# A change to a kernel

A Trainium2 kernel in raw Bass. Each change is traced through the code before it is run; then its result is given, and at the end why.

## The inputs

From the reference program:

~~~python
D_MODEL = 1024
BATCH = 1
SEQ = 512
DEPTH = 2
N_A_LAYERS = DEPTH // 2
N_B_LAYERS = DEPTH - N_A_LAYERS
SSM_EXPAND = 2
D_INNER = SSM_EXPAND * D_MODEL
SSM_HEAD_DIM = 64
SSM_HEADS = D_INNER // SSM_HEAD_DIM
SSM_GROUPS = 4
SSM_STATE = 128
CONV_WIDTH = 4
CHUNK = 256
CONV_DIM = D_INNER + 2 * SSM_GROUPS * SSM_STATE
SSM_IN_DIM = D_INNER + CONV_DIM + SSM_HEADS
MLA_HEADS = 16
QK_NOPE = 64
QK_ROPE = 32
V_HEAD = 64
Q_LORA = 384
KV_LORA = 256
ROPE_BASE = 10000.0
Q_BLOCK = 128
MLA_IN_DIM = Q_LORA + MLA_HEADS * V_HEAD
EPS = 1e-6
DEPTH_2 = 1
CHUNK_2 = 128
A_WIDTH = D_MODEL
A_HEADS = 8
A_HEAD_DIM = A_WIDTH // A_HEADS
B_WIDTH = D_MODEL
B_GROUPS = 16
B_GROUP_DIM = B_WIDTH // B_GROUPS
CONV_WIDTH_2 = 3
D_FF = ((8 * D_MODEL // 3 + 127) // 128) * 128
N_IN = 2 * A_WIDTH + 3 * B_WIDTH + 2 * D_MODEL
_drawn_inputs = setup_inputs
def setup_inputs(seed=0):
    out = dict(first_inputs(seed))
    for name, value in second_inputs(seed + 1).items():
        if name != "x":
            out[name + "_2"] = value
    return out
def setup_inputs(seed=0):
    import zlib
    import numpy as np
    out = dict(_drawn_inputs(seed))
    spreads = {}
    factors = {'g_pre': 3.906,
     'ssm_conv_b': 4.161,
     'ssm_g_out': 6.064,
     'kv_g_in': 8.0,
     'kv_g_latent': 8.0,
     'mla_g_q': 8.0,
     'g_final': 82.313,
     'sgu_norm_2': 100.375,
     'sgu_b_2': 92.041,
     'ffn2_norm_2': 20.116,
     'ssm_D': 2.926,
     'ffn1_norm_2': 8.0,
     'mix_norm_2': 3.879,
     'conv_w_2': 3.138,
     'w_proj_b_2': 3.172}
    for name, (base, spread) in spreads.items():
        noise = np.random.default_rng([zlib.crc32(name.encode()), seed]).standard_normal(out[name].shape)
        drawn = base * np.exp(spread * noise) if base else spread * noise
        out[name] = __import__('jax').numpy.asarray(drawn.astype(out[name].dtype))
    for name, factor in factors.items():
        out[name] = (out[name] * factor).astype(out[name].dtype)
    return out
~~~

## The kernel

This version passes the check below. Parts that the changes do not touch are left out, as marked.

~~~python
from collections import defaultdict
from contextlib import ExitStack
import numpy as np
import concourse.bass as bass
from concourse import mybir
F32 = mybir.dt.float32
F32R = mybir.dt.float32r
BF16 = mybir.dt.bfloat16
I32 = mybir.dt.int32
ACT = mybir.ActivationFunctionType
ALU = mybir.AluOpType
AX = mybir.AxisListType
D = 1024
S = 512
KT = D // 128
EPS = 1e-6
# ... lines 17 to 26 left out
MAGIC = 12582912.0
PI = float(np.float32(np.pi)) - 2e-7
# ... lines 29 to 35 stand in the diff
        ("kv_g_in", 8), ("kv_g_latent", 2), ("g_q", 3), ("g_final", 8), ("ffn1_norm", 8), ("mix_norm", 8),
        ("sgu_norm", 8), ("conv_w2", 24), ("ffn2_norm", 8), ("final_norm", 8), ("dt_bias", 1), ("A_log", 1),
# ... lines 38 to 93 left out
def ssm_steps():
    steps, due, gates, no = [], [], [], 0
    waiting, last = [], -1
    def tile(n, early=()):
# ... lines 98 to 100 left out
        side = list(early)
# ... lines 102 to 153 left out
    tile(1, [(1, ("mix", 0, 0)), (2, ("spread", 0)), (3, ("mix", 0, 1)), (5, ("mix", 0, 2)), (6, ("mix", 0, 3))])
# ... lines 155 to 159 left out
    tile(19, [(5, ("spread", 1)), (7, ("tok", 0))])
# ... lines 161 to 204 left out
    def up(self):
        self.n += 1
        return self.h
# ... lines 208 to 210 left out
        self.met = {}
    def wait_ge(self, sem, value):
        if self.met.get(sem.name, 0) < value:
            self.met[sem.name] = value
            self.engine.wait_ge(sem, value)
class Banks:
    def __init__(self):
        self.bank, self.full, self.empty, self.before, self.top = {}, {}, {}, {}, {}
    def place(self, key, bank, full, empty):
        self.bank[key], self.full[key], self.empty[key] = bank, full, empty
        self.before[key] = self.top.get(bank)
        self.top[bank] = key
# ... lines 223 to 229 left out
class Squares:
    def __init__(self):
        self.slot, self.square, self.folded, self.gone = {}, {}, {}, {}
        self.n, self.turn, self.last = 0, 0, [None, None]
    def add(self, key):
# ... lines 235 to 243 left out
        self.folded[key] = len(self.folded) + 1
# ... lines 245 to 247 left out
def build_in(nc, dr, out, top):
    def sem(name):
        return top.enter_context(nc.semaphore(name))
    def sb(name, shape, dt=F32, stack=top, side="right"):
        return stack.enter_context(nc.sbuf_tensor(name, shape, dt, side=side))
    def low(name, shape, dt, stack):
        return sb(name, shape, dt, stack, "left")
    wr = [low(f"wr{i}", [128, 1024], F32R, top) for i in range(NS)]
    wl = [low(f"wl{i}", [128, 1024], F32R, top) for i in range(NS)]
    XR = low("XR", [128, KT, S], F32R, top)
    XL = low("XL", [128, KT, S], F32R, top)
    raw = [sb(f"raw{i}", [128, 1024]) for i in range(NR)]
    H = sb("H", [128, KT, S])
    SQ = [sb(f"SQ{i}", [128, S]) for i in range(2)]
    ACC = sb("ACC", [128, S])
    TB = sb("TB", [128, S])
    RS = sb("RS", [128, S])
    cols, nv = vec_columns()
    vec = sb("vec", [128, nv])
    ident = sb("ident", [128, 128])
    ones = sb("ones", [128, 128])
    identb = sb("identb", [128, 128], BF16)
    mneg = sb("mneg", [128, 128], BF16)
# ... lines 271 to 276 stand in the diff
    SZ = [sb(f"SZ{i}", [128, S], F32, ph) for i in range(3)]
    DW = sb("DW", [128, KT, 32], F32, ph)
    ph2 = ExitStack()
    LL = [low(f"LL{i}", [128, 2, 1664], F32, ph2) for i in range(2)]
    BC = low("BC", [128, 2, S], F32, ph2)
    tri = low("tri", [128, S], F32, ph2)
    pick = low("pick", [128, 32], F32R, ph2)
    before = low("before", [128, 128], F32, ph2)
# ... lines 285 to 314 left out
    TQ = low("TQ", [128, S], F32, ph)
    RK = low("RK", [128, S], F32, ph)
    TA = low("TA", [128, S], F32, ph)
    TS = low("TS", [128, S], F32, ph)
    OT = low("OT", [128, S], F32, ph)
# ... lines 320 to 323 left out
    ph = ExitStack()
    HRS.append(low("ffn1HR", [128, FT, S], F32R, ph))
# ... lines 326 to 331 stand in the diff
    UG = low("UG", [128, 8, S], F32, ph2)
# ... lines 333 to 346 left out
    GAS.append([low(f"ffn2GA{i}", [128, S], F32, ph) for i in range(2)])
    UPS.append([low(f"ffn2UP{i}", [128, S], F32, ph) for i in range(2)])
    ph.close()
# ... lines 350 to 355 stand in the diff
    s_raw = [sem(f"s_raw{i}") for i in range(NR)]
# ... lines 357 to 359 left out
    s_hi, s_lo, s_unit = sem("s_hi"), sem("s_lo"), sem("s_unit")
# ... lines 361 to 366 stand in the diff
    a_step, v_step, g_step = Chain(sem("s_act_step")), Chain(sem("s_dve_step")), Chain(sem("s_pool_step"))
# ... lines 368 to 378 left out
    s_craw, s_kr, s_krope, s_ckhi, s_cklo = [sem("s_" + n) for n in ("craw", "kr", "krope", "ckhi", "cklo")]
    s_cqhi, s_cqlo = sem("s_cqhi"), sem("s_cqlo")
    s_rk, s_tq, s_sg, s_sgs, s_v, s_vt = sem("s_rk"), sem("s_tq"), sem("s_sg"), sem("s_sgs"), sem("s_v"), sem("s_vt")
# ... lines 382 to 385 left out
    s_hn, s_ga, s_gs, s_up, s_hg, s_hhi, s_hlo = [sem("s_" + n) for n in ("hn", "ga", "gs", "up", "hg", "hhi", "hlo")]
    s_vg, s_vsq, s_vgn, s_ug, s_ugg = [sem("s_" + n) for n in ("vg", "vsq", "vgn", "ug", "ugg")]
    s_mt, s_g1, s_gu, s_yahi, s_yalo = [sem("s_" + n) for n in ("mt", "g1", "gu", "yahi", "yalo")]
    s_c1, s_mid, s_cwx, s_ybhi, s_yblo = [sem("s_" + n) for n in ("c1", "mid", "cwx", "ybhi", "yblo")]
    s_e, s_es, s_proj, s_mg, s_mghi, s_mglo = [sem("s_" + n) for n in ("e", "es", "proj", "mg", "mghi", "mglo")]
# ... lines 391 to 395 left out
    unit = {name: i for i, name in enumerate(seq)}
    POOL_LO = range(unit["qa", 0], unit["qb", 3] + 1)
    DVE_HI = range(unit["qa", 0], unit["mla_out", 1] + 1)
# ... lines 399 to 414 stand in the diff
        return 8 * stage + t + 1
    sizes = {"g0": 4, "g1": 4, "g2": 4, "g3": 4, "kv": 8, "ck": 2, "cq": 3, "m1": 8, "m2": 8, "mx": 8, "f2": 8,
             "fin": 7}
    accs = {n: TB if n in ("g1", "g3", "m2") else ACC for n in ("x", *sizes)}
    sq = Squares()
# ... lines 420 to 428 left out
    bk = Banks()
# ... lines 430 to 470 left out
    bk.place("spread g3", 2, (s_spread, spreads["g3"] + 1), (s_ynorm, 16))
    ring = Ring([0, 1, 2, 4])
    for n in range(4):
# ... lines 474 to 493 stand in the diff
                     (s_vt, 4 * hf + i + 1))
# ... lines 495 to 500 left out
        for kind, g, i in pieces[h + 1]:
# ... lines 502 to 532 left out
    def place_ffn(f):
        ring = Ring([0, 1, 2, 4, 5, 6, 7] if f == 0 else [1, 2, 4, 5, 6, 7, 0])
        name = f"ffn{f + 1}"
        for j in range(2 * FT):
# ... lines 537 to 552 stand in the diff
            for p in range(2):
# ... lines 554 to 558 left out
                bk.place(("spread", p), b, (s_spread, spreads[f"fin{p}"] + 1), (s_fin, KT))
    place_ffn(0)
    for hf in range(2):
# ... lines 562 to 571 stand in the diff
            bk.place(("ug", j), ring.next(), whole("mix_in", j), (s_ug, j + 1))
# ... lines 573 to 625 left out
    def _(e):
# ... lines 627 to 643 left out
        def sums(key, at=0, bank=None):
            b = "sum " + (key if bank is None else bank)
            o = opened(b) if at == 0 else PB[bk.bank[b]]
            if key == "x":
                w.wait_ge(s_const, 3)
                w.wait_ge(s_xall, 1)
            else:
                w.wait_ge(s_fold, sq.folded[key, sizes[key] - 1])
            for i in range(4):
                m = e.matmul(o[:, at + i:at + i + 1], accs[key][:, 128 * i:128 * i + 128], ones[:, 0:1], start=True,
                             stop=True)
            m.then_inc(s_sums, 1)
        def spread(key):
            o = opened("spread " + key)
            w.wait_ge(*rooted[key])
            r4 = root_of.get(key, RN)
            for i in range(4):
                m = e.transpose(o[:, 128 * i:128 * i + 128], r4[:, i:i + 1].to_broadcast([128, 128]), ident[:, :])
            m.then_inc(s_spread, 1)
        def tile_of(key, name, n, xr, xl, k=KT, ready=None, side=None):
            o = opened(key)
            r, l = take(name, n)
            for t in range(k):
                if side is not None:
                    side(t)
                if ready is not None:
                    w.wait_ge(ready[0], ready[1] + t + 1)
                c = slice(128 * t, 128 * t + 128)
                m = three(o[:, :], r[:, c], l[:, c], xr[:, t, :], xl[:, t, :], t == 0, t == k - 1)
            m.then_inc(s_unit, 1)
# ... lines 674 to 741 left out
        def first_mixer():
# ... lines 743 to 745 left out
            for what, n, *more in steps:
                if what == "tile":
                    tile_of(("p", n), "ssm_in", n, XR, XL, ready=(s_xlo, 0) if n == 32 else None,
                            side=lambda t: [ssm_side(*x) for at, x in more[1] if at == t])
# ... lines 750 to 772 left out
        def latents():
            for k in range(4):
                r, l = take("kv_down", k)
                for t in (2 * k, 2 * k + 1):
# ... lines 777 to 800 stand in the diff
                    o = opened(("v", hf, i))
                    if i == 0:
                        r, l = take("ukv_v", hf)
# ... lines 804 to 877 left out
        def attention():
# ... lines 879 to 895 left out
            for n in range(3, 8):
                o = opened(("mo", n))
                r, l = take("mla_out", n)
                for t in range(KT):
                    w.wait_ge(s_xlo, tile_x(3, t))
                    c = slice(128 * t, 128 * t + 128)
                    m = three(o[:, :], r[:, c], l[:, c], XR[:, t, :], XL[:, t, :], t == 0, t == KT - 1)
                    if n == 7 and t < KT - 1:
                        m.then_inc(s_mlo, 1)
# ... lines 905 to 925 stand in the diff
                    r, l = take(name + "_out", 3 * c + n)
# ... lines 927 to 932 left out
        def early_sums(p):
            o = opened(("sum", p))
            w.wait_ge(s_fold, sq.folded["fin", 6])
# ... lines 936 to 978 left out
        def second_mixer():
            for hf in range(2):
                for k in range(4):
# ... lines 982 to 991 stand in the diff
                            tk = slice(128 * i, 128 * i + 128)
                            e.matmul(o[:, :], XR[:, t, tk], r[:, c], start=t == 0, stop=False)
                            e.matmul(o[:, :], XR[:, t, tk], l[:, c], start=False, stop=False)
# ... lines 995 to 1021 left out
                tile_of(("mx", n), "mix_out", n, MG[:, 0], MG[:, 1], ready=(s_mglo, 0))
# ... lines 1023 to 1030 left out
    def _(e):
# ... lines 1032 to 1044 left out
        def square(key, src, gain=1.0):
# ... lines 1046 to 1057 left out
        def gate(what, n):
            if what == "cgate":
                i = conv_no[n]
                dst = YN[:, n - 16, :] if n < 32 else BC[:, (n - 32) // 4, :]
# ... lines 1062 to 1070 left out
        def side(what, *m):
            if what == "prior":
                w.wait_ge(s_cm, 1)
                e.activation(HQ[:, :], CM[:, :], ACT.Copy).then_inc(s_hq, 1)
                w.wait_ge(s_hq, 1)
                for q in range(4):
                    o = e.activation(CH[0:32, 128 * q:128 * q + 128], HQ[32 * q:32 * q + 32, :].bitcast(F32), ACT.Copy)
                o.then_inc(s_chh, 1)
            elif what == "flip":
                w.wait_ge(*bk.full["flip"])
                e.activation(CMT[:, :, :].rearrange("p a b -> p (a b)"), PB[3][:, 128:256], ACT.Copy).then_inc(c.up(), 1)
                w.wait_ge(c.h, c.n)
                e.activation(NCT[:, :, :].rearrange("p a b -> p (a b)"), CMT[:, :, :].rearrange("p a b -> p (a b)"),
                             ACT.Copy, scale=-1.0)
                e.activation(DTT[:, :, :].rearrange("p a b -> p (a b)"), PB[3][:, 0:128], ACT.Copy).then_inc(s_nct, 1)
# ... lines 1086 to 1167 left out
        def latents():
# ... lines 1169 to 1179 left out
            for i, n in enumerate(MLA_ORDER):
                hi()
                if i == 0:
                    for t in range(2):
                        w.wait_ge(s_craw, t + 1)
                        w.wait_ge(s_rot, 1)
                        e.activation(CK[:, 0, t, :], craw[t], ACT.Copy, scale=col("kv_g_latent", t)).then_inc(s_ckhi, 1)
                        square(("ck", t), craw[t])
# ... lines 1188 to 1194 stand in the diff
                    e.activation(SG[:, n - 3, :], SG[:, n - 3, :], ACT.Silu).then_inc(s_sgs, 1)
            for hf in range(2):
# ... lines 1197 to 1203 stand in the diff
            b = bk.bank["pt", h, piece - 1]
# ... lines 1205 to 1274 left out
        def second_mixer():
            for hf in range(2):
                for k in range(4 + hf):
                    hi()
# ... lines 1279 to 1285 stand in the diff
                    e.activation(SQ[i % 2][:, :], part, ACT.Square, accum_out=vs[:, i, hf:hf + 1]).then_inc(s_vsq, 1)
# ... lines 1287 to 1351 left out
    def _(e):
# ... lines 1353 to 1371 left out
        def fold(*key):
            w.wait_ge(s_sq, sq.square[key])
            acc = accs[key[0]]
            if key[1] > 1:
                w.wait_ge(s_fold, sq.folded[key[0], key[1] - 1])
            i = sq.slot[key]
            e.tensor_tensor(acc[:, :], acc[:, :], SQ[i][:, :], ALU.add).then_inc(s_fold, 1)
        def x_lo(st, t, src, gain):
            w.wait_ge(s_xhi, tile_x(st, t))
            r = XR[:, t, :].bitcast(F32)
            if gain is None:
                e.tensor_tensor(XL[:, t, :], src, r, ALU.subtract).then_inc(s_xlo, 1)
            else:
                e.scalar_tensor_tensor(out=XL[:, t, :], in0=src, scalar=gain, in1=r, op0=ALU.mult,
# ... lines 1386 to 1391 stand in the diff
            for i in range(3):
                w.wait_ge(c.h, c.n)
                e.scalar_tensor_tensor(out=SS[:, k], in0=dst[:, k], scalar=1.0, in1=dst[:, k], op0=ALU.mult,
                                       op1=ALU.mult).then_inc(c.up(), 1)
                w.wait_ge(c.h, c.n)
                e.scalar_tensor_tensor(out=SS[:, k], in0=SS[:, k], scalar=-0.5, in1=SV[:, k], op0=ALU.mult,
                                       op1=ALU.mult).then_inc(c.up(), 1)
                w.wait_ge(c.h, c.n)
                m = e.scalar_tensor_tensor(out=dst[:, k], in0=SS[:, k], scalar=1.5, in1=dst[:, k], op0=ALU.add,
                                           op1=ALU.mult)
                m.then_inc(done if i == 2 and done is not None else c.up(), 1)
        def root(key, n=D):
            w.wait_ge(*bk.full["sum " + key])
            e.tensor_scalar(SV[:, :], PB[3][:, 0:4], 1.0 / n, EPS, ALU.mult, ALU.add).then_inc(s_sv, 1)
            w.wait_ge(s_sv, taken[key])
            newton(RN, s_root)
        def row_scale(key):
            b = bk.bank["spread " + key]
            w.wait_ge(*bk.full["spread " + key])
            e.tensor_copy(RS[:, :], PB[b][:, :]).then_inc(s_rs, 1)
        def sum_of(key, n):
            w.wait_ge(*bk.full["sum " + key])
            if key != "g0":
                w.wait_ge(s_groot, rooted[key][1] - 1)
            e.tensor_scalar(GV[:, :], PB[bk.bank["sum " + key]][:, 0:4], 1.0 / n, EPS, ALU.mult, ALU.add).then_inc(s_sv, 1)
# ... lines 1417 to 1464 left out
        def side(what, *m):
            if what == "xsum":
                root("x")
            elif what == "xscale":
                row_scale("x")
            elif what == "prior":
                w.wait_ge(*bk.full["prior"])
                e.tensor_copy(prior[:, :], PB[3][:, 0:1]).then_inc(s_pv, 1)
                w.wait_ge(s_pv, 1)
                e.tensor_scalar(CM[:, :], CM[:, :], prior[:, 0:1], None, ALU.add).then_inc(s_cm, 1)
                evict(16)
                w.wait_ge(s_hq, 1)
                e.tensor_tensor(T1[:, :], CM[:, :], HQ[:, :].bitcast(F32), ALU.subtract).then_inc(c.up(), 1)
                w.wait_ge(c.h, c.n)
                for q in range(4):
                    o = e.tensor_copy(CH[32:64, 128 * q:128 * q + 128], T1[32 * q:32 * q + 32, :])
                o.then_inc(s_chl, 1)
            elif what == "mix":
                g, k = m
                n = S - 128 * k
                w.wait_ge(*bk.full["mix", g, k])
                e.tensor_tensor(CB[g % 2][:, OFF[k]:OFF[k] + n], PB[bk.bank["mix", g, k]][:, 0:n], tri[:, 0:n],
                                ALU.mult).then_inc(s_cb, 1)
            elif what == "tok":
                t = m[0]
                j, h = t % 4, 2 * t
                w.wait_ge(*bk.full["tok", t])
                w.wait_ge(s_nct, 1)
                if t >= 4:
                    w.wait_ge(s_y, t - 3)
                e.tensor_tensor(XD[:, :, j, :].rearrange("p s (a d) -> p s a d", a=2),
                                PB[bk.bank["tok", t]][:, :].rearrange("p (s a d) -> p s a d", s=4, a=2),
                                DTT[:, :, h:h + 2].unsqueeze(3).to_broadcast([128, 4, 2, 64]), ALU.mult).then_inc(s_xd, 1)
            elif what == "gfold":
                fold(f"g{m[0]}", 3)
            elif what == "gsum":
                sum_of(f"g{m[0]}", 512)
            elif what == "gscale":
                key = f"spread g{m[0]}"
                w.wait_ge(*bk.full[key])
                for t in range(4 * m[0], 4 * m[0] + 4):
                    e.scalar_tensor_tensor(out=YN[:, t, :], in0=YN[:, t, :], scalar=col("g_out", t),
                                           in1=PB[bk.bank[key]][:, :], op0=ALU.mult, op1=ALU.mult).then_inc(s_ynorm, 1)
# ... lines 1508 to 1528 left out
        def residual(stage, n, key, half=False):
# ... lines 1530 to 1640 left out
        def latents():
            for k in range(4):
# ... lines 1643 to 1645 left out
                if k == 0:
# ... lines 1647 to 1663 stand in the diff
                        w.wait_ge(s_ckhi, t + 1)
                        e.scalar_tensor_tensor(out=CK[:, 1, t, :], in0=craw[t], scalar=col("kv_g_latent", t),
                                               in1=CK[:, 0, t, :].bitcast(F32), op0=ALU.mult,
                                               op1=ALU.subtract).then_inc(s_cklo, 1)
                if i == 1:
# ... lines 1669 to 1672 left out
                    e.tensor_copy(TA[96:128, :], TB[64:96, :]).then_inc(c.up(), 1)
                if i == 2:
                    w.wait_ge(c.h, c.n)
                    e.tensor_tensor(TS[64:128, :], TA[64:128, :], RS[64:128, :], ALU.mult).then_inc(c.up(), 1)
# ... lines 1677 to 1680 left out
                    e.tensor_tensor(OT[96:128, :], PB[2][96:128, :], TS[96:128, :], ALU.mult).then_inc(s_kr, 1)
                if i == 3:
                    w.wait_ge(s_kr, 1)
                    e.tensor_tensor(KH[0][64:96, :], KH[0][64:96, :], OT[64:96, :], ALU.add)
                    e.tensor_tensor(KH[0][96:128, :], KH[0][96:128, :], OT[96:128, :], ALU.subtract).then_inc(c.up(), 1)
                    w.wait_ge(c.h, c.n)
# ... lines 1687 to 1704 stand in the diff
                    e.tensor_tensor(craw[2 + n], o[:, :], RS[:, :], ALU.mult).then_inc(s_craw, 1)
# ... lines 1706 to 1709 left out
                    if n:
                        fold("cq", n)
                else:
# ... lines 1713 to 1718 stand in the diff
                    if i < 2:
# ... lines 1720 to 1722 left out
                    w.wait_ge(*bk.full["q", g, i])
                    w.wait_ge(s_tq, 1)
# ... lines 1725 to 1729 left out
                    e.tensor_tensor(qt[96:128, :], o[64:96, :], TA[64:96, :], ALU.mult).then_inc(s_qt, 1)
# ... lines 1731 to 1733 left out
                    else:
                        e.tensor_tensor(last[64:96, :], o[96:128, :], TA[96:128, :], ALU.mult)
                        e.tensor_tensor(last[96:128, :], o[96:128, :], TQ[96:128, :], ALU.mult).then_inc(s_qt, 1)
# ... lines 1737 to 1743 stand in the diff
                            w.wait_ge(s_sc, 4 * (h - 4) + 4)
                        e.tensor_tensor(KH[h % 4][0:64, :], o[64 * p:64 * p + 64, :], RK[64 * p:64 * p + 64, :],
                                        ALU.mult).then_inc(s_kh, 1)
        def attention():
            project(-1)
            for h in range(18):
                if h < 16:
# ... lines 1751 to 1753 left out
                    for i, b, at, full in ((3, 2, 0, 1), (2, 3, 0, 3), (0, 3, 384, 3), (1, 4, 0, 4)):
                        n = 128 * (i + 1)
                        w.wait_ge(s_sc, 4 * h + full)
# ... lines 1757 to 1797 left out
        def ffn_side(f, j):
            if f == 0 and j == 0:
# ... lines 1800 to 1831 stand in the diff
                lo()
                ffn_side(f, j)
                for i in ffn_turn(f, j):
                    up, t = i % 2, i // 2
# ... lines 1836 to 1842 stand in the diff
                    e.tensor_tensor(hu, o[:, :], RS[:, :], ALU.mult).then_inc(s_up, 1)
# ... lines 1844 to 1848 left out
            for n in range(KT):
                for _ in range(3):
                    lo()
                w.wait_ge(s_hn, 8)
# ... lines 1853 to 1855 left out
        def second_mixer():
            for hf in range(2):
                for k in range(4):
# ... lines 1859 to 1868 stand in the diff
            w.wait_ge(c.h, c.n)
            e.tensor_scalar(SV[:, :], vr[:, :], 1.0 / D, EPS, ALU.mult, ALU.add).then_inc(c.up(), 1)
# ... lines 1871 to 1876 left out
            for j in range(10):
                if 1 <= j < 8:
                    lo()
                if j >= 2:
                    k = j - 2
                    o = PB[bk.bank["mt", k]]
                    g1 = G1[k % 3]
                    w.wait_ge(*bk.full["mt", k])
                    w.wait_ge(s_bias, 16)
                    e.scalar_tensor_tensor(out=g1[:, :].rearrange("p (c q) -> p c q", c=4),
                                           in0=o[:, :].rearrange("p (c q) -> p c q", c=4), scalar=col("sgu_norm", k),
                                           in1=BB[:, 128 * k:128 * k + 128].unsqueeze(1).to_broadcast([128, 4, 128]),
                                           op0=ALU.mult, op1=ALU.add).then_inc(s_g1, 1)
                    w.wait_ge(s_g1, k + 1)
                    w.wait_ge(s_ugg, k + 1)
                    e.tensor_tensor(g1[:, :], g1[:, :], UG[:, k, :], ALU.mult).then_inc(s_gu, 1)
                    w.wait_ge(s_yahi, k + 1)
# ... lines 1894 to 1900 stand in the diff
                m = e.memset(TP[i][:, S + 1:S + 2], 0.0)
            m.then_inc(c.up(), 1)
            w.wait_ge(c.h, c.n)
            for j in range(8):
# ... lines 1905 to 1907 left out
                w.wait_ge(*bk.full["c1", j])
                e.tensor_tensor(C1[:, :], PB[bk.bank["c1", j]][:, :], RS[:, :], ALU.mult).then_inc(s_c1, 1)
                lo()
                w.wait_ge(s_c1, j + 1)
                w.wait_ge(*bk.full["mid", j])
                e.tensor_tensor(mid, PB[bk.bank["mid", j]][:, :], C1[:, :], ALU.mult).then_inc(s_mid, 1)
                w.wait_ge(s_mid, j + 1)
                e.tensor_tensor(mid, mid, RS[:, :], ALU.mult).then_inc(c.up(), 1)
                w.wait_ge(c.h, c.n)
                e.tensor_scalar(cw, TP[i][:, 0:S], col("conv_w2", 3 * j), None, ALU.mult).then_inc(c.up(), 1)
# ... lines 1918 to 1929 left out
            for j in range(8):
                for p in range(2):
# ... lines 1932 to 1934 left out
                    w.wait_ge(*bk.full["e", j, p])
                    e.tensor_tensor(x, PB[bk.bank["e", j, p]][:, :], RS[:, :], ALU.mult).then_inc(s_e, 1)
                    lo()
                    w.wait_ge(*bk.full["proj", j, p])
# ... lines 1939 to 1942 left out
                e.tensor_tensor(m, m, TP[j % 2][:, 0:S], ALU.add).then_inc(s_mg, 1)
                w.wait_ge(s_mghi, j + 1)
                e.tensor_tensor(MG[:, 1, j, :], m, MG[:, 0, j, :].bitcast(F32), ALU.subtract).then_inc(s_mglo, 1)
            for n in range(8):
                lo()
# ... lines 1948 to 1953 stand in the diff
        for t in range(KT):
            x_lo(0, t, H[:, t, :], col("g_pre0", t))
# ... lines 1956 to 1962 left out
        for t in range(1, KT):
# ... lines 1964 to 1966 left out
            e.tensor_tensor(ACC[:, :], ACC[:, :], xsq[t], ALU.add).then_inc(s_xall if t == KT - 1 else c.up(), 1)
# ... lines 1968 to 1987 left out
            e.tensor_scalar(RT[:, k], PB[bk.bank["sum", p]][:, 4 + 2 * p:6 + 2 * p], 1.0 / D, EPS, ALU.mult,
                            ALU.add).then_inc(c.up(), 1)
# ... lines 1990 to 1993 left out
            e.scalar_tensor_tensor(out=SV[:, k], in0=PB[bk.bank["sum", p]][:, k], scalar=1.0 / D, in1=RT[:, k],
                                   op0=ALU.mult, op1=ALU.add).then_inc(s_sv, 1)
# ... lines 1996 to 2021 left out
    def _(e):
# ... lines 2023 to 2055 left out
        def spread_decay(h):
# ... lines 2057 to 2060 left out
            if h >= 6:
                w.wait_ge(s_ll, h - 1)
# ... lines 2063 to 2069 stand in the diff
            if key in ("g1", "g2", "g3"):
                w.wait_ge(s_spread, spreads[key])
            e.tensor_scalar(dst[:, :].bitcast(I32), GV[:, :].bitcast(I32), -0.5, float(0x5F3759DF), ALU.mult,
                            ALU.add).then_inc(c.up(), 1)
            for i in range(3):
                w.wait_ge(c.h, c.n)
                e.tensor_tensor(GW[:, :], dst[:, :], dst[:, :], ALU.mult).then_inc(c.up(), 1)
                mul(GW, GW, GV)
                w.wait_ge(c.h, c.n)
# ... lines 2079 to 2089 stand in the diff
            e.tensor_tensor(H[:, n, 256:512], H[:, n, 256:512], RS[:, 256:512], ALU.mult).then_inc(s_poolfin, 1)
def lhs_tiles(w, cols):
# ... lines 2092 to 2111 left out
    f["mla_in"] = lhs_tiles(z["mla_w_in"][0], np.arange(1408))
    up = z["kv_w_up"].reshape(256, 16, 128)
# ... lines 2114 to 2181 left out
~~~

## The check

Each version is built for the chip and then run in the instruction-level simulator with its race detector on. The run must end, and the outputs must be finite and agree with the reference within bounds. A version can fail by a data race, a semaphore race, a deadlock, NaN or inf, wrong values, a read of memory that it has not written, or a refusal by the build. The simulator fills memory that was never written with NaN and refuses most reads of bytes that still belong to an earlier tile.

## Change 1, to the kernel above

~~~diff
--- before.py
+++ after.py
@@ -29,7 +29,7 @@
 OFF = [0, 512, 896, 1152]
 POFF = [0, 128, 384, 768]
 TOFF = [0, 512, 1024, 896]
-READY = [3, 1]
+READY = [3, 3]
 POOL_OUT = [0, 1]
 MLA_ORDER = [3, 4, 5, 6, 0, 1, 2, 7, 8, 9, 10]
 VECS = [("g_pre0", 8), ("g_pre1", 8), ("conv_w", 96), ("conv_b", 24), ("ssm_D", 16), ("g_out", 16),
@@ -271,6 +271,9 @@
     SV, SS, RN, RQ, RT, RP, GV, GW, GN = [sb(n, [128, 4]) for n in ("SV", "SS", "RN", "RQ", "RT", "RP", "GV", "GW",
                                                                      "GN")]
     gain2 = sb("gain2", [128, KT])
+    QP, QV, QS, QW = [sb(n, [128, 16]) for n in ("QP", "QV", "QS", "QW")]
+    QA, QB = [sb(n, [128, 32]) for n in ("QA", "QB")]
+    QT32 = [sb(f"QT32{i}", [128, 32]) for i in range(2)]
     PB = [top.enter_context(nc.psum_tensor(f"pb{i}", [128, S], F32)) for i in range(8)]
     ph = ExitStack()
     YN = sb("YN", [128, 16, S], F32, ph)
@@ -326,6 +329,7 @@
     HLS.append(low("ffn1HL", [128, FT, S], F32R, ph))
     GAS.append([low(f"ffn1GA{i}", [128, S], F32, ph) for i in range(2)])
     UPS.append([low(f"ffn1UP{i}", [128, S], F32, ph) for i in range(2)])
+    RX = low("RX", [128, S], F32, ph)
     ph.close()
     YA = low("YA", [128, 2, 8, S], F32R, ph)
     VG = low("VG", [128, 4, 1024], F32, ph2)
@@ -350,6 +354,12 @@
     xsq = [ACC[:, :], SQ[0][:, :], SQ[1][:, :], CV[0][:, :], CV[1][:, :], TB[:, :], CB[0][:, 0:512], CB[0][:, 512:1024]]
     X, Kk, C = [SZ[1][:, 128 * i:128 * i + 128] for i in range(3)]
     cum = nc.dram_tensor("cum", (1, 4, 32, 128), F32, kind="Internal").ap()
+    row_no = {n: i for i, n in enumerate(("kv", "ck", "cq", "first", "both", "mx", "f2"))}
+    rows = nc.dram_tensor("rows", (len(row_no), 16, 32), F32, kind="Internal").ap()
+    def row_of(key):
+        return rows[row_no[key]:row_no[key] + 1].rearrange("a b c -> a (b c)").to_broadcast([128, S])
+    def columns_of(key):
+        return rows[row_no[key]].rearrange("(c q) j -> (q j) c", q=4)
     def col(name, i=0):
         at = cols[name][0] + i
         return vec[:, at:at + 1]
@@ -361,6 +371,8 @@
     s_xhi, s_xlo = sem("s_xhi"), sem("s_xlo")
     s_res = sem("s_res")
     s_sq, s_fold, s_sums, s_sv = sem("s_sq"), sem("s_fold"), sem("s_sums"), sem("s_sv")
+    s_red, s_row4, s_rowout, s_rows, s_cols = [sem("s_" + n) for n in ("red", "row4", "rowout", "rows", "cols")]
+    s_rowx = sem("s_rowx")
     s_groot, s_root, s_spread, s_rs, s_vroot = [sem("s_" + n) for n in ("groot", "root", "spread", "rs", "vroot")]
     s_const, s_warm = sem("s_const"), sem("s_warm")
     s_xsq, s_xall = sem("s_xsq"), sem("s_xall")
@@ -399,16 +411,15 @@
     steps, last_gates, tail = ssm_steps()
     convs = [x[1] for x in steps if x[0] == "conv"]
     conv_no = {n: i for i, n in enumerate(convs)}
-    spreads = {n: i for i, n in enumerate(("x", "g0", "g1", "g2", "g3", "kv", "ck", "cq", "both", "first", "mix", "f2",
-                                           "fin0", "fin1"))}
-    sums_no = {n: i + 1 for i, n in enumerate(("x", "g0", "g1", "g2", "g3", "kv", "ck", "cq", "m1", "m2", "mx", "f2",
-                                               "fin0", "fin1"))}
-    rooted = {n: (s_root, i + 1) for i, n in enumerate(("x", "kv", "first", "both", "mx", "f2", "fin0", "fin1"))}
-    rooted.update({n: (s_groot, i + 1) for i, n in enumerate(("g0", "g1", "g2", "g3", "ck", "cq"))})
-    rooted["mix"] = rooted["mx"]
-    root_of = {"both": RQ, "ck": RT, **{n: GN for n in ("g0", "g1", "g2", "g3", "cq")}}
-    taken = {n: i + 1 for i, n in enumerate(("x", "g0", "g1", "g2", "g3", "kv", "ck", "cq", "m", "m2", "mx", "f2", "fin0",
-                                            "fin1"))}
+    spreads = {n: i for i, n in enumerate(("x", "g0", "g1", "g2", "g3", "fin0", "fin1"))}
+    sums_no = {n: i + 1 for i, n in enumerate(("x", "g0", "g1", "g2", "g3", "fin0", "fin1"))}
+    rooted = {n: (s_root, i + 1) for i, n in enumerate(("x", "fin0", "fin1"))}
+    rooted.update({n: (s_groot, i + 1) for i, n in enumerate(("g0", "g1", "g2", "g3"))})
+    root_of = {n: GN for n in ("g0", "g1", "g2", "g3")}
+    taken = {n: i + 1 for i, n in enumerate(("x", "g0", "g1", "g2", "g3", "fin0", "fin1"))}
+    reduced = {n: (s_red, i + 1) for i, n in enumerate(("kv", "ck", "cq", "m1", "m2", "mx", "f2"))}
+    row_at = {n: (s_rows, 16 * i + 16) for i, n in enumerate(("kv", "ck", "cq", "both", "mx", "f2"))}
+    row_at["first"] = (s_rowx, 16)
     def whole(name, n):
         return s_unit, unit[name, n] + 1
     def tile_x(stage, t):
@@ -474,20 +485,9 @@
         bk.place(("ob", n), ring.next(), whole("ssm_out_b", 2 * n + 1), (s_res, 5 + n))
     for n in range(3):
         bk.place(("kd", n), n, whole("kv_down", 3), (s_craw, n + 1) if n < 2 else (s_kr, 1))
-    bk.place("sum kv", 3, (s_sums, sums_no["kv"]), (s_sv, taken["kv"]))
     ring = Ring([4, 5, 6, 0, 1])
     for i, n in enumerate(MLA_ORDER):
         bk.place(("mi", n), ring.next(), whole("mla_in", n), (s_craw, 3 + n) if n < 3 else (s_sg, n - 2))
-        if i == 0:
-            bk.place("spread kv", 3, (s_spread, spreads["kv"] + 1), (s_rs, 2))
-        if i == 2:
-            bk.place("sum ck", 7, (s_sums, sums_no["ck"]), (s_sv, taken["ck"]))
-        if i == 5:
-            bk.place("spread ck", 7, (s_spread, spreads["ck"] + 1), (s_rk, 1))
-        if i == 8:
-            bk.place("sum cq", 3, (s_sums, sums_no["cq"]), (s_sv, taken["cq"]))
-        if i == 10:
-            bk.place("spread cq", 3, (s_spread, spreads["cq"] + 1), (s_tq, 1))
     for hf in range(2):
         for i in range(4):
             bk.place(("v", hf, i), ring.next(), (s_v, 3 * hf + i + 1) if i < 3 else whole("ukv_v", hf),
@@ -537,16 +537,6 @@
             up, t = j % 2, j // 2
             bk.place((name, up, t), ring.next(), whole(name + "_in", FT * up + t),
                      (s_up if up else s_ga, FT * f + t + 1))
-            if f == 0 and j == 1:
-                bk.place("sum m", 3, (s_sums, sums_no["m2"]), (s_sv, taken["m2"]))
-            if f == 0 and j == READY[0]:
-                bk.place("spread both", 3, (s_spread, spreads["both"] + 1), (s_rs, 3))
-            if f == 0 and j == READY[0] + 2:
-                bk.place("spread first", 3, (s_spread, spreads["first"] + 1), (s_hn, 8))
-            if f == 1 and j == 0:
-                bk.place("sum f2", 3, (s_sums, sums_no["f2"]), (s_sv, taken["f2"]))
-            if f == 1 and j == READY[1]:
-                bk.place("spread f2", 3, (s_spread, spreads["f2"] + 1), (s_rs, 5))
         for c in range(KT if f == 0 else KT - 1):
             bk.place((name, 2, c), ring.next(), whole(name + "_out", 3 * c + 2), (s_res, 16 * (f + 1) + c + 1))
         if f == 1:
@@ -562,10 +552,6 @@
         for i in range(4):
             bk.place(("vg", hf, i), ((4, 5, 6, 7), (0, 1, 2, 4))[hf][i], whole("mix_v", 4 * hf + 3),
                      (s_vg, 4 * hf + i + 1))
-        if hf == 0:
-            bk.place("sum mx", 3, (s_sums, sums_no["mx"]), (s_sv, taken["mx"]))
-        else:
-            bk.place("spread mix", 3, (s_spread, spreads["mix"] + 1), (s_rs, 4))
     ring, mring = Ring([5, 6, 7]), Ring([0, 1, 2, 4])
     for j in range(10):
         if j < 8:
@@ -777,24 +763,11 @@
                     w.wait_ge(s_xlo, tile_x(1, t))
                     for n in range(3):
                         o = opened(("kd", n)) if t == 0 else PB[n]
-                        if t == 7 and n == 2:
-                            sums("kv")
                         c = slice(384 * (t % 2) + 128 * n, 384 * (t % 2) + 128 * n + 128)
                         m = three(o[:, :], r[:, c], l[:, c], XR[:, t, :], XL[:, t, :], t == 0, t == 7)
                 m.then_inc(s_unit, 1)
-            def side(i):
-                if i == 0:
-                    spread("kv")
-                if i == 2:
-                    sums("ck")
-                if i == 5:
-                    spread("ck")
-                if i == 8:
-                    sums("cq")
-                if i == 10:
-                    spread("cq")
-            for i, n in enumerate(MLA_ORDER):
-                tile_of(("mi", n), "mla_in", n, XR, XL, ready=(s_xlo, 16), side=lambda t: side(i) if t == 7 else None)
+            for n in MLA_ORDER:
+                tile_of(("mi", n), "mla_in", n, XR, XL, ready=(s_xlo, 16))
             w.wait_ge(s_cklo, 2)
             for hf in range(2):
                 for i in range(4):
@@ -905,21 +878,9 @@
                 m.then_inc(s_unit, 1)
         def ffn(f):
             name = f"ffn{f + 1}"
-            def side(j):
-                if f == 0 and j == 1:
-                    sums("m1", 0, "m")
-                    sums("m2", 4, "m")
-                if f == 0 and j == READY[0]:
-                    spread("both")
-                if f == 0 and j == READY[0] + 2:
-                    spread("first")
-                if f == 1 and j == 0:
-                    sums("f2")
-                if f == 1 and j == READY[1]:
-                    spread("f2")
             for j in range(2 * FT):
                 tile_of((name, j % 2, j // 2), name + "_in", FT * (j % 2) + j // 2, XR, XL,
-                        ready=(s_xlo, 32 if f == 0 else 48), side=lambda t: side(j) if t == 7 else None)
+                        ready=(s_xlo, 32 if f == 0 else 48))
             for c in range(KT if f == 0 else KT - 1):
                 o = opened((name, 2, c))
                 for n in range(3):
@@ -982,10 +943,6 @@
                     r, l = take("mix_v", 4 * hf + k)
                     for t in (2 * k, 2 * k + 1):
                         c = slice(512 * (t % 2), 512 * (t % 2) + 512)
-                        if t == 6 and hf == 0:
-                            sums("mx")
-                        if t == 6 and hf == 1:
-                            spread("mix")
                         w.wait_ge(s_xlo, tile_x(5, t))
                         for i in range(4):
                             o = opened(("vg", hf, i)) if t == 0 else PB[bk.bank["vg", hf, i]]
@@ -1188,7 +1145,7 @@
                 if n < 3:
                     w.wait_ge(s_craw, 3 + n)
                     e.activation(CQ[:, 0, n, :], craw[2 + n], ACT.Copy, scale=col("g_q", n)).then_inc(s_cqhi, 1)
-                    w.wait_ge(s_sums, sums_no["ck"])
+                    w.wait_ge(*reduced["ck"])
                     square(("cq", n), craw[2 + n])
                 else:
                     w.wait_ge(s_sg, n - 2)
@@ -1197,7 +1154,7 @@
                 hi()
                 for i in range(4):
                     w.wait_ge(*bk.full["v", hf, i])
-                    w.wait_ge(s_groot, 5)
+                    w.wait_ge(s_cols, 16)
                     e.activation(VT[:, i, 512 * hf:512 * hf + 512], PB[bk.bank["v", hf, i]][:, :], ACT.Copy,
                                  scale=RT[:, i:i + 1]).then_inc(s_vt, 1)
         def turned(h, piece, c0, c1):
@@ -1279,7 +1236,7 @@
                 for i in range(4):
                     part = VG[:, i, 512 * hf:512 * hf + 512]
                     w.wait_ge(*bk.full["vg", hf, i])
-                    w.wait_ge(*rooted["mx"])
+                    w.wait_ge(s_cols, 32)
                     e.activation(part, PB[bk.bank["vg", hf, i]][:, :], ACT.Gelu_apprx_tanh,
                                  scale=RN[:, i:i + 1]).then_inc(s_vg, 1)
                     w.wait_ge(s_vg, 4 * hf + i + 1)
@@ -1386,6 +1343,45 @@
                                        op1=ALU.subtract).then_inc(s_xlo, 1)
         def then(sem_, last):
             return sem_ if last else c.up()
+        def mean_row(key, n, scratch):
+            w.wait_ge(s_fold, sq.folded[key, sizes[key] - 1])
+            e.transpose(scratch[:, :], accs[key][:, :]).then_inc(c.up(), 1)
+            w.wait_ge(c.h, c.n)
+            e.tensor_reduce(QP[:, :], scratch[:, :].rearrange("p (b j) -> p b j", j=32), AX.X, ALU.add).then_inc(c.up(), 1)
+            w.wait_ge(c.h, c.n)
+            for q in range(4):
+                m = e.tensor_copy(scratch[0:32, 16 * q:16 * q + 16], QP[32 * q:32 * q + 32, :])
+            m.then_inc(c.up(), 1)
+            w.wait_ge(c.h, c.n)
+            e.tensor_reduce(QV[0:32, :], scratch[0:32, 0:64].rearrange("p (q b) -> p b q", q=4), AX.X,
+                            ALU.add).then_inc(s_red, 1)
+            w.wait_ge(*reduced[key])
+            if n is not None:
+                e.tensor_scalar(QV[0:32, :], QV[0:32, :], 1.0 / n, EPS, ALU.mult, ALU.add).then_inc(c.up(), 1)
+                w.wait_ge(c.h, c.n)
+        def row_root(dst):
+            e.tensor_scalar(dst[0:32, 0:16].bitcast(I32), QV[0:32, :].bitcast(I32), -0.5, float(0x5F3759DF), ALU.mult,
+                            ALU.add).then_inc(c.up(), 1)
+            for i in range(3):
+                w.wait_ge(c.h, c.n)
+                e.scalar_tensor_tensor(out=QS[0:32, :], in0=dst[0:32, 0:16], scalar=1.0, in1=dst[0:32, 0:16],
+                                       op0=ALU.mult, op1=ALU.mult).then_inc(c.up(), 1)
+                w.wait_ge(c.h, c.n)
+                e.scalar_tensor_tensor(out=QS[0:32, :], in0=QS[0:32, :], scalar=-0.5, in1=QV[0:32, :], op0=ALU.mult,
+                                       op1=ALU.mult).then_inc(c.up(), 1)
+                w.wait_ge(c.h, c.n)
+                e.scalar_tensor_tensor(out=dst[0:32, 0:16], in0=QS[0:32, :], scalar=1.5, in1=dst[0:32, 0:16],
+                                       op0=ALU.add, op1=ALU.mult).then_inc(c.up(), 1)
+            w.wait_ge(c.h, c.n)
+        def send_row(key, src):
+            k = row_no[key]
+            if k >= 2:
+                w.wait_ge(s_rowout, 16 * (k - 1))
+            e.transpose(QT32[k % 2][0:32, :], src[0:32, :]).then_inc(s_row4, 1)
+        def row_norm(key, n):
+            mean_row(key, n, SQ[0])
+            row_root(QA)
+            send_row(key, QA)
         def newton(dst, done, k=slice(0, 4)):
             e.tensor_scalar(dst[:, k].bitcast(I32), SV[:, k].bitcast(I32), -0.5, float(0x5F3759DF), ALU.mult,
                             ALU.add).then_inc(c.up(), 1)
@@ -1647,17 +1643,16 @@
                     after_residual(7, "kv", 1, "kv_g_in")
                 if k == 1:
                     fold("kv", 7)
+                    row_norm("kv", D)
                 if k == 3:
                     for i in range(6):
                         x_lo(2, i, H[:, i, :], col("g_pre1", i))
-                    root("kv")
             for t in range(6, KT):
                 x_lo(2, t, H[:, t, :], col("g_pre1", t))
             for i, n in enumerate(MLA_ORDER):
                 lo()
                 if i == 0:
-                    row_scale("kv")
-                    w.wait_ge(s_rs, 2)
+                    w.wait_ge(*row_at["kv"])
                     w.wait_ge(*whole("kv_down", 3))
                     for t in range(2):
                         e.tensor_tensor(craw[t], PB[t][:, :], RS[:, :], ALU.mult).then_inc(s_craw, 1)
@@ -1687,18 +1682,9 @@
                     for k in range(1, 4):
                         e.tensor_copy(KH[k][64:128, :], KH[0][64:128, :]).then_inc(s_krope, 1)
                 if i == 2:
-                    sum_of("ck", 256)
-                if i == 5:
-                    w.wait_ge(*bk.full["spread ck"])
-                    e.tensor_copy(RK[:, :], PB[7][:, :]).then_inc(s_rk, 1)
-                if i == 8:
-                    sum_of("cq", 384)
-                if i == 10:
-                    w.wait_ge(*bk.full["spread cq"])
-                    w.wait_ge(s_krope, 3)
-                    e.tensor_tensor(TQ[:, :], PB[3][:, :], TB[:, :], ALU.mult)
-                    e.tensor_tensor(TA[64:128, :], PB[3][64:128, :], TA[64:128, :], ALU.mult)
-                    e.tensor_copy(TS[96:128, :], PB[3][96:128, :]).then_inc(s_tq, 1)
+                    row_norm("ck", 256)
+                if i == 7:
+                    row_norm("cq", 384)
                 o = PB[bk.bank["mi", n]]
                 w.wait_ge(*bk.full["mi", n])
                 if n < 3:
@@ -1713,6 +1699,11 @@
                     e.tensor_tensor(SG[:, n - 3, :], o[:, :], RS[:, :], ALU.mult).then_inc(s_sg, 1)
             for hf in range(2):
                 lo()
+            w.wait_ge(*row_at["cq"])
+            w.wait_ge(s_krope, 3)
+            e.tensor_tensor(TQ[:, :], OT[:, :], TB[:, :], ALU.mult)
+            e.tensor_tensor(TA[64:128, :], OT[64:128, :], TA[64:128, :], ALU.mult)
+            e.tensor_copy(TS[96:128, :], OT[96:128, :]).then_inc(s_tq, 1)
         def project(h):
             for kind, g, i in pieces[h + 1]:
                 if kind == "q":
@@ -1737,7 +1728,7 @@
                 else:
                     o = PB[bk.bank["k", g, i]]
                     w.wait_ge(*bk.full["k", g, i])
-                    w.wait_ge(s_rk, 1)
+                    w.wait_ge(*row_at["ck"])
                     for p in range(2):
                         h = 4 * g + 2 * i + p
                         if h >= 4:
@@ -1800,32 +1791,28 @@
                 fold("m1", 7)
                 fold("m2", 7)
             if f == 0 and j == 1:
-                w.wait_ge(s_sums, sums_no["m2"])
-                e.tensor_scalar(SV[:, :], PB[3][:, 0:4], 1.0 / D, EPS, ALU.mult, ALU.add).then_inc(s_sv, 1)
-                w.wait_ge(s_sv, taken["m"])
-                newton(RN, s_root)
-                w.wait_ge(*rooted["first"])
-                e.tensor_tensor(RP[:, :], RN[:, :], RN[:, :], ALU.mult).then_inc(c.up(), 1)
-                w.wait_ge(c.h, c.n)
-                e.tensor_tensor(RP[:, :], RP[:, :], PB[3][:, 4:8], ALU.mult).then_inc(s_sv, 1)
-                w.wait_ge(s_sv, taken["m2"])
-                e.tensor_scalar(SV[:, :], RP[:, :], 1.0 / D, EPS, ALU.mult, ALU.add).then_inc(c.up(), 1)
-                w.wait_ge(c.h, c.n)
-                newton(RQ, None)
-                w.wait_ge(c.h, c.n)
-                e.tensor_tensor(RQ[:, :], RQ[:, :], RN[:, :], ALU.mult).then_inc(s_root, 1)
-            if f == 0 and j == READY[0]:
-                row_scale("both")
+                mean_row("m1", D, SQ[0])
+                row_root(QA)
+                send_row("first", QA)
+                e.tensor_tensor(QW[0:32, :], QA[0:32, 0:16], QA[0:32, 0:16], ALU.mult).then_inc(c.up(), 1)
+                w.wait_ge(c.h, c.n)
+                mean_row("m2", None, SQ[1])
+                e.tensor_tensor(QV[0:32, :], QV[0:32, :], QW[0:32, :], ALU.mult).then_inc(c.up(), 1)
+                w.wait_ge(c.h, c.n)
+                e.tensor_scalar(QV[0:32, :], QV[0:32, :], 1.0 / D, EPS, ALU.mult, ALU.add).then_inc(c.up(), 1)
+                w.wait_ge(c.h, c.n)
+                row_root(QB)
+                e.tensor_tensor(QB[0:32, 0:16], QB[0:32, 0:16], QA[0:32, 0:16], ALU.mult).then_inc(c.up(), 1)
+                w.wait_ge(c.h, c.n)
+                send_row("both", QB)
             if f == 0 and READY[0] + 2 <= j < READY[0] + 6:
-                w.wait_ge(*bk.full["spread first"])
+                w.wait_ge(*row_at["first"])
                 for n in (2 * (j - READY[0] - 2), 2 * (j - READY[0] - 2) + 1):
-                    e.scalar_tensor_tensor(out=H[:, n, :], in0=H[:, n, :], scalar=col("g_final", n), in1=PB[3][:, :],
+                    e.scalar_tensor_tensor(out=H[:, n, :], in0=H[:, n, :], scalar=col("g_final", n), in1=RX[:, :],
                                            op0=ALU.mult, op1=ALU.mult).then_inc(s_hn, 1)
             if f == 1 and j == 0:
                 fold("f2", 7)
-                root("f2")
-            if f == 1 and j == READY[1]:
-                row_scale("f2")
+                row_norm("f2", D)
         def ffn(f, gain):
             name = f"ffn{f + 1}"
             for j in range(2 * FT):
@@ -1836,7 +1823,7 @@
                     ga, hu = GAS[f][t % 2][:, :], UPS[f][t % 2][:, :]
                     o = PB[bk.bank[name, up, t]]
                     w.wait_ge(*bk.full[name, up, t])
-                    w.wait_ge(s_rs, 3 if f == 0 else 5)
+                    w.wait_ge(*row_at["both" if f == 0 else "f2"])
                     if not up:
                         e.tensor_tensor(ga, o[:, :], RS[:, :], ALU.mult).then_inc(s_ga, 1)
                         continue
@@ -1859,10 +1846,8 @@
                     lo()
                     if k == 0 and hf == 0:
                         fold("mx", 7)
-                    if k == 3 and hf == 0:
-                        root("mx")
-                    if k == 3 and hf == 1:
-                        row_scale("mix")
+                    if k == 1 and hf == 0:
+                        row_norm("mx", D)
             lo()
             w.wait_ge(s_vsq, 8)
             e.tensor_tensor(vr[:, :], vs[:, :, 0], vs[:, :, 1], ALU.add).then_inc(c.up(), 1)
@@ -1894,7 +1879,7 @@
                     e.tensor_tensor(YA[:, 1, k, :], g1[:, :], YA[:, 0, k, :].bitcast(F32), ALU.subtract).then_inc(s_yalo, 1)
                 if j < 8:
                     w.wait_ge(*bk.full["ug", j])
-                    w.wait_ge(s_rs, 4)
+                    w.wait_ge(*row_at["mx"])
                     e.tensor_tensor(UG[:, j, :], PB[bk.bank["ug", j]][:, :], RS[:, :], ALU.mult).then_inc(s_ug, 1)
             for i in range(2):
                 e.memset(TP[i][:, 0:1], 0.0)
@@ -1948,6 +1933,8 @@
                 residual(3, n, ("mx", n))
                 after_residual(n, "f2", 6, "ffn2_norm")
         e.memset(RQ[:, :], 0.0).then_inc(s_warm, 1)
+        for q in (QA, QB):
+            e.memset(q[:, :], 0.0).then_inc(c.up(), 1)
         for i in range(2):
             e.memset(U[i][:, 0:3], 0.0).then_inc(c.up(), 1)
         w.wait_ge(s_vec, 16)
@@ -2063,7 +2050,7 @@
             e.dma_start(DB[h % 2][:, :].rearrange("p (a b) -> p a b", a=4),
                         cum[:, :, h, :].to_broadcast([128, 4, 128])).then_inc(s_db[h % 2], 16)
         ahead = {"g0": range(4, 16), "g1": range(16, 28), "g2": range(28, 32)}
-        for key, dst in (("g0", GN), ("g1", GN), ("g2", GN), ("g3", GN), ("ck", RT), ("cq", GN)):
+        for key, dst in (("g0", GN), ("g1", GN), ("g2", GN), ("g3", GN)):
             for h in ahead.get(key, ()):
                 spread_decay(h)
             w.wait_ge(s_sv, taken[key])
@@ -2079,11 +2066,38 @@
                 e.tensor_scalar(GW[:, :], GW[:, :], -0.5, 1.5, ALU.mult, ALU.add).then_inc(c.up(), 1)
                 w.wait_ge(c.h, c.n)
                 e.tensor_tensor(dst[:, :], dst[:, :], GW[:, :], ALU.mult).then_inc(s_groot if i == 2 else c.up(), 1)
+        def row_out(key):
+            k = row_no[key]
+            w.wait_ge(s_row4, k + 1)
+            e.dma_start(rows[k], QT32[k % 2][0:16, :]).then_inc(s_rowout, 16)
+        def row_in(key, dst):
+            w.wait_ge(s_rowout, 16 * row_no[key] + 16)
+            e.dma_start(dst[:, :], row_of(key)).then_inc(row_at[key][0], 16)
+        def cols_in(key, dst):
+            with nc.allow_non_contiguous_dma(reason="a column of four from a row"):
+                e.dma_start(dst[:, :], columns_of(key)).then_inc(s_cols, 16)
+        row_out("kv")
+        row_in("kv", RS)
+        row_out("ck")
+        row_in("ck", RK)
+        cols_in("ck", RT)
+        row_out("cq")
+        row_in("cq", OT)
         for j in POOL_LO:
             w.wait_ge(s_lo, j)
             w.wait_ge(s_hi, j + 1)
             e.tensor_tensor(wl[j % NS][:, 0:width(j)], raw[j % NR][:, 0:width(j)],
                             wr[j % NS][:, 0:width(j)].bitcast(F32), ALU.subtract).then_inc(s_lo, 1)
+        row_out("first")
+        row_out("both")
+        row_in("both", RS)
+        row_in("first", RX)
+        row_out("mx")
+        w.wait_ge(s_rowout, 16 * row_no["mx"] + 16)
+        cols_in("mx", RN)
+        row_in("mx", RS)
+        row_out("f2")
+        row_in("f2", RS)
         w.wait_ge(s_prescale, len(POOL_OUT))
         w.wait_ge(s_lastrow, 1)
         for i, n in enumerate(POOL_OUT):
~~~

### Trace

1. The hunks in order.
- `READY` becomes `[3, 3]`.
- New small tiles: QP, QV, QS, QW `[128,16]`; QA, QB and two QT32 `[128,32]`. RX `[128,512]` joins the ffn1 phase.
- New DRAM tensor `rows` (7,16,32), with the views `row_of` and `columns_of`.
- New semaphores: s_red, s_row4, s_rowout, s_rows, s_cols, s_rowx.
- The numbering maps shrink to x, g0..g3, fin0, fin1. The sum and spread placements in banks 3 and 7 go, and so do the matching PE calls.
- ACT waits: `reduced["ck"]`, and s_cols 16 and 32.
- DVE gains mean_row, row_root, send_row and row_norm. TQ/TA/TS now read OT, `first` reads RX, and QA and QB are memset.
- Pool loses ck and cq from its root loop and gains row DMAs around POOL_LO.

2. Arithmetic of mean_row. The DVE transpose works in 32x32 blocks, so scratch[32q+j, 32b+i] = acc[32q+i, 32b+j]. The reduce over i gives QP[32q+j, b]. Four copies put quadrant q in scratch[0:32, 16q:16q+16]. The view `"p (q b) -> p b q"` sums over q, so QV[j,b] is the whole sum for token 32b+j. send_row transposes QA[0:32,:] and Pool stores `QT32[k % 2][0:16, :]`, which is [b,j]. Flattened, that is 32b+j, the token. In `columns_of`, b = 4c+q sends token 128c+32q+j to partition 32q+j, column c. This is the shape that `RT[:, i:i+1]` needs.

3. Is QA fully written? row_root writes columns 0:16, while the transpose reads 32. The line `for q in (QA, QB): e.memset(q[:, :], 0.0)` fills the rest, on the same DVE before any use. QT32 rows 0:32 are written before rows 0:16 are read. No unwritten read remains there.

4. Same-engine dependencies on DVE. The Trainium skill warns that the DRAIN does not make a same-engine read-after-write safe. Each producer here carries `c.up()`, s_red or s_fold, followed by a wait. The second reduce raises s_red and `w.wait_ge(*reduced[key])` follows; row_root ends in a wait on c. For "first", QW is awaited before m2, and QB's product is awaited before `send_row("both", QB)`. The s_red numbers are kv 1, ck 2, cq 3, m1 4, m2 5, mx 6, f2 7, which is the call order.

5. Could ACT write a square into SQ[0] while it is scratch? After kv, the ck squares need s_craw, which DVE raises after row_norm. After ck, the cq squares wait on s_red 2, raised once scratch and ACC have been read. cq runs at i = 7, and its last fold is at i = 6 (n = 2). At ffn1 j = 1 both m1 and m2 were folded at j = 0, and no key is being squared. For mx, ACT's vsq writes sit behind s_cols 32, downstream of the mx row. For f2, the next squares follow ffn2 residuals by DVE. Each case is ordered by data.

6. s_rowout, by values. Each row_out adds 16: kv 16, ck 32, cq 48, first 64, both 80, mx 96, f2 112. The skill warns that two DMAs in flight on one semaphore can satisfy a wait together. DVE's waits are cq 16, first 32, both 48, mx 64, f2 80. The ck out goes after Pool itself waited 16, cq after 32, and first after 48. first and both may overlap. The mx wait of 64 could be met by a mixture, except that DVE has already waited `row_at["both"]`, which follows Pool's wait for 80. The mx out follows 80 as well. No wait is ambiguous.

7. s_rows: kv 16, ck 32, cq 48, both 64, mx 80, f2 96, with first on s_rowx. DVE sends cq without waiting for the ck row. Is 32 then awaited too early? The first later wait on DVE is cq's 48, which needs both in full; `project` then asks for 32, which `met` skips. The ck row is issued only after DVE passed 16, because row_norm("ck") at i = 2 follows the wait at i = 0. s_cols holds 16 until mx.

8. Overwrites by DMA. RS is written by kv, both, mx and f2. Its printed readers in these phases are on DVE before the matching send_row, and the DMA follows s_row4. OT is used by DVE at i = 2 and 3 as scratch, and the cq row arrives after i = 7. TQ reads OT after `wait_ge(*row_at["cq"])`, before `project(-1)`. RK is loaded after i = 2, when TA, TS and OT of the same phase are already in use. RX is loaded after s_row4 has counted ffn1's own rows, past attention. RT and RN are read by ACT behind s_cols; RN's old reader was the x spread.

9. Deadlock? Pool now stands at row_out("cq") before POOL_LO. DVE reaches i = 7 using its own lo() on mla_in; POOL_LO starts at qa, later. DVE waits for the cq row after the ukv_v lo() calls, and Pool has issued that row before the loop. POOL_LO ends at qb 3, ahead of ffn1, so first and both follow. The mx and f2 rows need only DVE. Pool's later s_prescale work comes after f2.

10. READY[1] from 1 to 3. The body of ffn_turn is left out. With eviction starting at j = 3, PE has seven banks in either ring, the setting ffn1 already uses.

11. Removed PE work. Counts must still match: sums x, g0..g3, fin0, fin1 are 1..7, and taken is the same. Spreads are 0..6, rooted fin0 is s_root 2, and g3 is s_groot 4. ACT's old `s_groot, 5` became s_cols. Banks 3 and 7 lose occupants together with the waits in their chains. Left-out lines that might name s_rs or s_rk are not seen.

12. Legality and space. `tensor_scalar` on I32 views follows newton's form; two-input operations all start at partition 0. Small tiles add 64·4 + 128·4 = 768 bytes, RX 2 KiB; the total cannot be formed. The column DMA's 4-byte runs are 512 pieces, far below the descriptor limit, and lie inside `allow_non_contiguous_dma`.

13. Weighing. No fault was met. The riskiest new access is the SQ[0] scratch beside ACT's squares, closed by `w.wait_ge(*reduced["ck"])` and the s_craw and s_cols orders. Next is the shared use of s_rows, closed by the wait for 48. What remains is space and unseen lines. The forecast is that the version passes.

Verdict before the run: it passes the check (chance of passing: 77 in 100).

### Result

The version passed the check. It also gave the right result on a Trainium2 chip.

## Why change 1 passed

A near version failed with a semaphore race:

~~~text
SemaphoreRace: DVE (I-13937) waits for semaphore $131 s_rows >= 64, which can be met by Pool (I-15856) (incremented it to 64) and also by Pool (I-15857) (incremented it to 80): on hardware the wait may pass after either.
~~~

From that version to this one:

~~~diff
--- before.py
+++ after.py
@@ -373,4 +373,5 @@
     s_sq, s_fold, s_sums, s_sv = sem("s_sq"), sem("s_fold"), sem("s_sums"), sem("s_sv")
     s_red, s_row4, s_rowout, s_rows, s_cols = [sem("s_" + n) for n in ("red", "row4", "rowout", "rows", "cols")]
+    s_rowx = sem("s_rowx")
     s_groot, s_root, s_spread, s_rs, s_vroot = [sem("s_" + n) for n in ("groot", "root", "spread", "rs", "vroot")]
     s_const, s_warm = sem("s_const"), sem("s_warm")
@@ -418,5 +419,6 @@
     taken = {n: i + 1 for i, n in enumerate(("x", "g0", "g1", "g2", "g3", "fin0", "fin1"))}
     reduced = {n: (s_red, i + 1) for i, n in enumerate(("kv", "ck", "cq", "m1", "m2", "mx", "f2"))}
-    row_at = {n: (s_rows, 16 * i + 16) for i, n in enumerate(("kv", "ck", "cq", "both", "first", "mx", "f2"))}
+    row_at = {n: (s_rows, 16 * i + 16) for i, n in enumerate(("kv", "ck", "cq", "both", "mx", "f2"))}
+    row_at["first"] = (s_rowx, 16)
     def whole(name, n):
         return s_unit, unit[name, n] + 1
@@ -2071,5 +2073,5 @@
         def row_in(key, dst):
             w.wait_ge(s_rowout, 16 * row_no[key] + 16)
-            e.dma_start(dst[:, :], row_of(key)).then_inc(s_rows, 16)
+            e.dma_start(dst[:, :], row_of(key)).then_inc(row_at[key][0], 16)
         def cols_in(key, dst):
             with nc.allow_non_contiguous_dma(reason="a column of four from a row"):
~~~

The place most easily broken is the pair of row loads that Pool issues back to back: `row_in("both", RS)` and `row_in("first", RX)`. No wait orders their completion. The Trainium skill's DMA page gives the deciding rule: each engine posts its own +1, so a wait on a semaphore shared by two DMAs in flight can be filled by the later one's increments.

In the near version both loads raised s_rows, with `both` at 64 and `first` at 80. The message names this: the DVE wait for `s_rows >= 64` can be met by Pool I-15856 or I-15857. By the skill page, RS could then be read partly stale on a chip; the near version's chip run is not shown.

`row_at["first"] = (s_rowx, 16)`, with `then_inc(row_at[key][0], 16)`, leaves `both` as the only DMA that can bring s_rows to 64. The next increment, mx to 80, needs a row that DVE sends only after that wait.

The ck and cq loads still share s_rows. They hold because DVE's first later wait is cq's 48, which needs both in full. The 32 asked for in `project` is never issued, since `self.met` already holds 48. On s_rowout, Pool waits for 80 before loading either row.

The trace in hindsight. The forecast was right. Step 7 decided it: s_rows 16, 32, 48, 64, 80, 96, `first` on s_rowx, and the ck/cq sharing closed by the wait for 48. It did not spell out that `both` and `first` are in flight together, though its numbers cover that.

Step 12 is false in "two-input operations all start at partition 0": `e.tensor_tensor(TA[64:128, :], OT[64:128, :], TA[64:128, :], ALU.mult)` starts both inputs at 64, in one quadrant, so it stays legal. Step 4 overstates in "Each producer here carries": of the four `tensor_copy` instructions in mean_row only the last carries `c.up()`, so the wait covers the other three only because VectorE's queue is in order, which the race detector accepted.

Steps 10 and 11 rested partly on left-out lines, and step 12 left the space total open. The successful build and run settle space, the READY change and the removed counts for this version.

To carry over. When DMA loads that can be in flight together are moved onto one counting semaphore, check for each intermediate wait value whether a later load's increments could fill it. Either each wait actually issued, unless the waiting engine already knows it met, must cover every load whose increments are ordered neither after that wait nor after the increments it counts, or the loads need separate semaphores.
